# A change to a kernel

A Trainium2 kernel in raw Bass. Each change is traced through the code before it is run; then its result is given, and at the end why.

## The inputs

From the reference program:

~~~python
D_MODEL = 1024
BATCH = 1
SEQ = 512
DEPTH = 2
N_A_LAYERS = DEPTH // 2
N_B_LAYERS = DEPTH - N_A_LAYERS
D_SSM = D_MODEL
SSM_GROUP = 16
N_GROUPS = D_SSM // SSM_GROUP
STATE = 64
N_HEADS = 16
HEAD_DIM = 64
D_ATT = N_HEADS * HEAD_DIM
D_FF = 2816
CONV_W = 3
Q_BLOCK = 128
EPS = 1e-6
DT_MIN = 1e-3
DT_MAX = 1e-1
CTX_LEN = 256
GRID_W = 64
ROPE_BASE = 10000.0
GQA_HEADS = 8
GQA_KV_HEADS = 2
GQA_HEAD_DIM = 64
MLA_HEADS = 8
MLA_Q_RANK = 256
MLA_KV_RANK = 128
MLA_NOPE_DIM = 64
MLA_ROPE_DIM = 32
MLA_V_DIM = 64
ATTN_WIDTH = GQA_HEADS * GQA_HEAD_DIM + MLA_HEADS * MLA_V_DIM
ATTN_SPLITS = (GQA_HEADS * GQA_HEAD_DIM, GQA_KV_HEADS * GQA_HEAD_DIM, GQA_KV_HEADS * GQA_HEAD_DIM,
               MLA_Q_RANK, MLA_KV_RANK, MLA_ROPE_DIM, ATTN_WIDTH)
ATTN_IN = (GQA_HEADS + 2 * GQA_KV_HEADS) * GQA_HEAD_DIM + MLA_Q_RANK + MLA_KV_RANK + MLA_ROPE_DIM + ATTN_WIDTH
HY_WIDTH = D_MODEL
HY_ORDER = 2
HY_SHORT = 3
HY_BANDS = 16
HY_EMB = 1 + 2 * HY_BANDS
HY_FFN = 64
def setup_inputs(seed=0):
    out = dict(first_inputs(seed))
    for name, value in second_inputs(seed + 1).items():
        if name != "x":
            out[name + "_2"] = value
    return out
def setup_inputs(seed=0):
    import zlib
    import numpy as np
    out = dict(_drawn_inputs(seed))
    spreads = {}
    factors = {'norm_mix': 5.403,
     'norm_ffn': 2.794,
     'norm_kv': 5.363,
     'norm_final': 2.871,
     'ssm_a_re': 8.0,
     'ssm_b_re': 3.208,
     'ssm_b_im': 3.172,
     'ssm_c_re': 3.218,
     'ssm_c_im': 3.164,
     'ffn_conv_b': 8.0,
     'ctx_2': 3.129,
     'ada_b_2': 4.483,
     'norm_w_2': 4.952,
     'attn_q_norm_2': 8.0,
     'attn_k_norm_2': 8.0,
     'mla_q_norm_2': 8.0,
     'mla_kv_norm_2': 8.0,
     'hy_conv_b_2': 21.495,
     'hy_ffn_b1_2': 4.393,
     'hy_ffn_b2_2': 3.472,
     'hy_freq_2': 8.0}
    for name, (base, spread) in spreads.items():
        noise = np.random.default_rng([zlib.crc32(name.encode()), seed]).standard_normal(out[name].shape)
        drawn = base * np.exp(spread * noise) if base else spread * noise
        out[name] = __import__('jax').numpy.asarray(drawn.astype(out[name].dtype))
    for name, factor in factors.items():
        out[name] = (out[name] * factor).astype(out[name].dtype)
    return out
~~~

## The kernel

This version passes the check below. Parts that the changes do not touch are left out, as marked.

~~~python
from contextlib import ExitStack
import numpy as np
import concourse.bass as bass
from concourse import mybir
ALU = mybir.AluOpType
ACT = mybir.ActivationFunctionType
AX = mybir.AxisListType
F32 = mybir.dt.float32
F32R = mybir.dt.float32r
P = 128
D = 1024
KT = D // P
L = 512
LC = 256
LA = LC + L
F = 2816
FT = F // P
# ... lines 18 to 22 left out
HD = 64
# ... lines 24 to 26 left out
HALF = KT * P
HALVES = 2 * FT + 3 * KT
BIG = 29760
FB = L // 2
# ... lines 31 to 46 left out
def build(nc, A, out):
    ctx = ExitStack()
    with ctx:
        def sb(name, w):
            return ctx.enter_context(nc.sbuf_tensor(name, [P, w], F32))
        def sem(name):
            return ctx.enter_context(nc.semaphore(name))
# ... lines 54 to 56 left out
        sq = sb("sq", 4 * L)
        rms = sb("rms", L)
        scr = sb("scr", 4 * L)
        ada = sb("ada", 2 * 48)
        small = sb("small", 640)
        masks = ctx.enter_context(nc.sbuf_tensor("masks", [P, 2, P], mybir.dt.bfloat16))
        with nc.sbuf_tensor("Hb", [P, KT * L], F32) as Hb, nc.sbuf_tensor("ring", [P, SLOTS * PANEL], F32) as ring, \
# ... lines 64 to 74 left out
        ctx.enter_context(nc.sbuf_tensor("rest", [P, KT * L + SLOTS * PANEL + BIG], F32))
# ... lines 76 to 78 left out
        def mat(n):
            return mats[:, MATS[n] * P:(MATS[n] + 1) * P]
# ... lines 81 to 86 left out
        S = {n: sem(n) for n in (
            "consts_in", "x_in0", "x_in1", "x_in2", "x_in3", "ssm_in", "sq_ready", "sq_used", "h_ready", "x_ready",
            "dve_step", "act_step", "pool_step", "ssm_par_act", "ba_ready", "pw_ready", "hid_one", "d_in", "ada_in0",
            "ada_in1", "w_hi", "w_lo", "w_read", "h_raw", "yt_hi", "h_hi", "h_lo", "gate_hi", "ada_step",
            "ada_sums", "masks_ready", "ca_ready", "bbz_ready", "x_states", "k_diag", "t_zero", "t_in0", "t_in_pool0", "t_in1", "t_in_pool1", "t_in2", "t_in_pool2", "t_in3", "t_in_pool3",
            "conv_base", "silu_ready", "ln_ready", "sp_raw", "cum_done", "s_lat",
            "rn_ready", "ctx_ready", "lat_scaled", "x_normed", "sq_sum",
            "ks_hi", "ks_both", "qs_hi", "qs_both", "qs_last",
            "q_split", "k_split", "q_both0", "q_both1", "q_both2", "q_both3", "k_both",
            "w3_in", "conv_done", "lo_done", "k_rest", "q_low",
# ... lines 97 to 103 stand in the diff
            "arg_ready", "w3_mixed", "first_ready", "larger")}
        freed, filled, last_release, tile = [0] * 8, [0] * 8, [None] * 8, {}
        turn = [0]
        def take(pe, key, bank=None, n=1, release=None):
            if bank is None:
# ... lines 109 to 121 left out
        def ps(key, n=1):
            b = tile[key][0]
            return psum[:, b:b + n, :] if n > 1 else psum[:, b, :]
        def full(key):
            return bank_full[tile[key][0]], tile[key][1]
        def free(key):
            return tile[key][2]
        def fills(ins, key):
            ins.then_inc(bank_full[tile[key][0]], 1)
        def frees(ins, key):
            ins.then_inc(bank_free[tile[key][0]], 1)
# ... lines 133 to 174 left out
                              ("hy", 32), ("wo3", 8), ("end", 0)):
            HALVES_AT[name_] = n_
            n_ += count_
        def split_buf(name, k):
            return sq[:, (2 + k % 2) * L:(3 + k % 2) * L] if name == "nw1" else scr[:, (k % 4) * L:(k % 4 + 1) * L]
# ... lines 180 to 187 stand in the diff
        def values_read(n):
            p_ = n // 2
            return full(("o2", p_ // 2)) if p_ % 2 else (S["o2_part"], p_ // 2 + 1)
        block = ctx.enter_context(nc.Block())
        def bigv(at, w):
            return big[:, at:at + w]
# ... lines 194 to 198 left out
        BLOCKS, SIZE = 4, NC_ // 4
        AP = ring[:, 3 * PANEL:3 * PANEL + 2048].rearrange("p (a j r g) -> p a j r g", a=2, j=SIZE, r=2)
        LOCAL = bigv(P2 + 1536, 512).rearrange("p (a b r g) -> p a b r g", a=2, b=BLOCKS, r=2)
        ADDED = [sq[:, 1024 * i:1024 * i + 960].rearrange("p (j r g) -> p j r g", j=SIZE - 1, r=2) for i in range(2)]
        TURNED = rms[:, P:P + 192].rearrange("p (b r g) -> p b r g", b=BLOCKS - 1, r=2)
# ... lines 204 to 207 left out
        XST = bigv(XS, 65 * 64).rearrange("p (c r g) -> p c r g", c=65, r=2)
        CAR = bigv(CAO, 4608).rearrange("p (g j h) -> p g j h", g=GH, j=9)
        CAI = bigv(CAO + 4608, 4608).rearrange("p (g j h) -> p g j h", g=GH, j=9)
        BB = sq[:, 0:1024].rearrange("p (r g h) -> p r g h", r=2, g=GH)
# ... lines 212 to 228 left out
        H_PARTS = {"ffn0": (LATE_HI, LATE_LO), "kv": (LATE_HI, LATE_LO), "mix1": (HHI, HLO), "ffn1": (HHI, HLO),
# ... lines 230 to 262 left out
        KQ = [v[:, 3 * L:4 * L] for v in (scr, sq)]
# ... lines 264 to 267 left out
        LN_ = [scr[:, 0:ZW], sq[:, 0:ZW]]
# ... lines 269 to 273 left out
        SP_PARTS = ((512, ZW), (0, 512))
# ... lines 275 to 277 left out
        HA = bigv(0, KT * LA).rearrange("p (k t) -> p k t", k=KT)
        XC = Hb[:, 0:KT * LC].rearrange("p (k t) -> p k t", k=KT)
        LAT_HI = [f_hi[:, 6144 + k * L:6144 + (k + 1) * L] for k in range(KT)]
        LAT_LO = [v[:, at:at + L] for v, at in [(f_hi, 10240), (f_hi, 10752)] + [(f_lo, k * L) for k in range(5)] +
                  [(f_lo, 7680)]]
        QM = bigv(0, 4096).rearrange("p (h t) -> p h t", h=8)
# ... lines 284 to 297 stand in the diff
        ROPE = bigv(27648, 4 * L).rearrange("p (a t) -> p a t", a=4)
        KPE = Hb[:, 0:LA]
        QPE = [Hb[:, 1024 + g * L:1024 + (g + 1) * L] for g in range(2)]
        Z0 = bigv(0, 4096).rearrange("p (k t) -> p k t", k=KT)
        Z1 = bigv(4096, 4096).rearrange("p (k t) -> p k t", k=KT)
        Z2 = bigv(8192, 4096).rearrange("p (k t) -> p k t", k=KT)
        ZT = sq[:, :].rearrange("p (s n) -> p s n", s=4)
# ... lines 305 to 311 left out
        CS = scr[:, :].rearrange("p (a n) -> p a n", a=2)
        PD = bigv(26624, 2048)
        OCS = bigv(28672, 1024).rearrange("p (a n) -> p a n", a=2)
        SILU_G = (rms[:, 0:L], sq[:, 0:L])
# ... lines 316 to 328 left out
        HID = (sq[:, 0:512], bigv(28672, 512))
        EMB = bigv(29184, 512)
# ... lines 331 to 369 left out
        SUM_COLS = ffn_buf[:, 0:32 * (KT + 2)].rearrange("p (k n) -> p k n", k=KT + 2)
# ... lines 371 to 386 left out
        def _(pe):
# ... lines 388 to 395 left out
            def sum_product(o, w, v, first, last):
                for j in range(4):
                    i = pe.matmul(o[32 * j:32 * j + 32, 0:P], w, v[:, j * P:(j + 1) * P], start=first, stop=last,
                                  skip_group_check=True)
                return i
            def sums_before(name):
                o = take(pe, ("norm", name))
                pe.wait_ge(S["sq_sum"], sq_sums(name, KT - 2))
                ones = SUM_COLS[:, KT, :] if name == "nw0" else mat("ones")[:, 0:32]
# ... lines 405 to 412 left out
            def factor(name):
                def mid(t):
# ... lines 415 to 417 left out
                    if t == 1:
                        if name == "kv":
                            o = take(pe, ("rc", name))
                            pe.wait_ge(S["rn_ready"], WIDE_NORMS.index(name) + 1)
# ... lines 422 to 442 left out
            def spread(name):
# ... lines 444 to 446 left out
                pe.wait_ge(S["rn_ready"], WIDE_NORMS.index("nw0" if name == "final" else name) + 1)
# ... lines 448 to 454 left out
            def lin(name, w, nb, src, kts=KT, wait=None, n=L, ms=2, x_base=None, beside=None):
                for p_ in range(nb):
                    s, wp = panel(pe, w[p_][:, :], kts)
                    for m in range(ms):
                        key = (name, ms * p_ + m)
                        o = take(pe, key, release=x_release(x_base, ms * p_ + m))
                        for k in range(kts):
                            if wait and p_ == 0 and m == 0:
# ... lines 463 to 574 left out
            def lin_split(key_of, w, tiles, hi_wait, lo_wait, beside=None, x_base=None, h=(HHI, HLO), mid=None, row_last=False):
                h_of, l_of = [(lambda k, v=v: v[k] if isinstance(v, list) else v[:, k, :]) for v in h]
                for t in range(tiles):
                    key = key_of(t)
                    o = take(pe, key, release=x_release(x_base, t))
                    hi, lo = half_panel(pe, w[t][:, :], KT)
# ... lines 581 to 612 left out
            def ffn(l):
# ... lines 614 to 618 left out
                for m in range(KT):
                    key = (f"down{l}", m)
                    o = take(pe, key, release=x_release(8 + 16 * l, m))
                    for kc in range(3):
                        kn = min(KT, FT - KT * kc)
                        hi, lo = half_panel(pe, A[f"ffn_w_down{l}"][m][:, kc * HALF:kc * HALF + kn * P], kn)
# ... lines 625 to 646 left out
            for c in range(2):
                tiles = [take(pe, ("v", c, t)) for t in range(4)]
                for q in range(4):
                    hi, lo = half_panel(pe, A["kv_v"][4 * c + q][:, :], KT)
                    hi, lo = (w.rearrange("p k n -> p (k n)").rearrange("p (k n) -> p k n", k=2) for w in (hi, lo))
# ... lines 652 to 668 left out
            def scores(h):
# ... lines 670 to 680 left out
                for i in (1, 3, 2, 0):
# ... lines 682 to 685 left out
                    pe.matmul(zblk(o, i), KS[:, h, i * P:(i + 1) * P], Q_TWICE[h][:, i * P:L], start=i != 3, stop=False,
                              skip_group_check=True)
                    pe.matmul(zblk(o, i), K_ALONE[h % 2][i], Q_LOW[h // 2][:, i * P:L], start=False, stop=False,
                              skip_group_check=True)
                    m = pe.matmul(zblk(o, i)[:, 0:P], masks[:, 0, :], masks[:, 1, :], start=False, stop=False,
                                  skip_group_check=True)
# ... lines 692 to 694 left out
            def cumulate(h):
# ... lines 696 to 699 left out
                def tri(i, sp):
                    return pe.matmul(zblk(o, i), NEGTRI, sp[:, ZAT[i]:ZAT[i] + L - P * i], start=False, stop=True,
                                     skip_group_check=True)
# ... lines 703 to 720 left out
            def values(t, late):
# ... lines 722 to 731 left out
                for i in (1, 2, 3) if late else (0,):
                    for h in (2 * t, 2 * t + 1):
                        r = 64 * (h % 2)
                        m = pe.matmul(o[r:r + 64, i * P:L], VT[:, i, h * HD:(h + 1) * HD],
                                      WT[h % 4][:, ZAT[i]:ZAT[i] + L - P * i], start=i == 0, stop=i == 3,
                                      skip_group_check=True)
# ... lines 738 to 748 left out
            lin_split(lambda t: ("wo", t), A["attn_w_o"], 8, o_wait, o_wait, x_base=16, h=(LATE_HI, LATE_LO))
# ... lines 750 to 757 left out
            def keys(what, seg, src, n):
                wp, c0, c1 = {"ka": (kvp, 0, P), "ckv": (ckvp, 0, P), "kpe": (ckvp, P, 192)}[what]
                o = take(pe, (what, seg))
                for k in range(KT):
                    if what == "kpe":
                        r0 = 64 * (k % 2)
                        i = pe.matmul(o[r0:r0 + 64, 0:n], wp[:, k, c0:c1], src(k), start=k < 2, stop=k >= KT - 2,
                                      skip_group_check=True)
# ... lines 766 to 833 left out
            def sm_scores(n):
# ... lines 835 to 843 left out
                if n == 32:
                    pe.wait_ge(S["q_pe_in"], 128)
                    for t in range(4):
                        pe.wait_ge(*free(("qm", t)))
                        for seg in range(2):
                            pe.wait_ge(*free(("km", t, seg)))
                    pe.wait_ge(S["km_ready"], 8)
                qs = slice(qt * P, (qt + 1) * P)
                for c in range(2):
# ... lines 853 to 856 left out
                    else:
                        i = pe.matmul(o[:, c, 0:384], QM[0:96, h - 8, qs], KM[0:96, h - 8, ks], start=True, stop=True)
                fills(i, key)
            def sm_turn(n):
                for c in range(2):
# ... lines 862 to 870 stand in the diff
                t, q = p_ // 4, p_ % 2
                key = ("o2", p_ // 2)
                if q == 0:
                    take(pe, key, bank=6 + (p_ // 2) % 2)
                o = ps(key)
                if p_ == 0:
                    pe.wait_ge(*free(("va", 1)))
                    for m in range(6):
                        pe.wait_ge(*free(("vm", m)))
                for n in (2 * p_, 2 * p_ + 1):
                    for c in range(2):
                        pe.wait_ge(*free(("pt", n, c)))
                for m in range(6):
# ... lines 884 to 906 stand in the diff
                i_ = HID_BESIDE.index(m)
                o = take(pe, ("hid", i_))
                pe.wait_ge(*((S["hid_ready"], 1) if i_ else (S["hid_in"], 32)))
                w, h = (small[0:64, 64:128], HID[0][0:64, :]) if i_ else (small[0:33, 0:64], EMB[0:33, :])
                fills(pe.matmul(o[0:64, :], w, h, start=True, stop=True), ("hid", i_))
            enter_halves([full(("s", 39))])
            lin_split(lambda t: ("wo2", t), A["attn_w_out"], 8, lambda k: pe.wait_ge(S["g_hi"], k + 1),
# ... lines 914 to 916 left out
            pe.wait_ge(S["hid_one"], 1)
            pe.wait_ge(S["w3_mixed"], 8)
            pe.wait_ge(S["first_ready"], 3)
            def filter_norm(u):
# ... lines 921 to 923 left out
                for c in range(4):
                    i = pe.matmul(o[:, c:c + 1], FSUM[u % 2][:, c * P:(c + 1) * P], mat("ones")[:, 0:1], start=True, stop=True)
# ... lines 926 to 1010 left out
            lin_split(lambda t: (f"z{t // 8}" if t < 24 else "zg", t % 8), A["hy_in"], 32, h_hi_wait("nw1"), h_lo_wait("nw1"),
                      beside=convolve)
            lin_split(lambda t: ("wo3", t), A["hy_w_out"], 8, lambda k: pe.wait_ge(S["z_hi"], k + 1),
# ... lines 1014 to 1053 left out
        def _(act):
            steps = [0]
            def step(i):
                i.then_inc(S["act_step"], 1)
                steps[0] += 1
            def own():
                act.wait_ge(S["act_step"], steps[0])
            n_used, n_x = [0], [0]
            def norm(name, ready=None, then=None, mid=None):
# ... lines 1063 to 1065 left out
                if name in WIDE_NORMS[2:]:
                    act.wait_ge(*full(("rb", WIDE_NORMS[WIDE_NORMS.index(name) - 2])))
# ... lines 1068 to 1114 left out
            def root(name):
# ... lines 1116 to 1118 left out
                frees(act.activation(rows_of(name), ps(("norm", name))[:, 0:P], ACT.Sqrt,
                                     bias=col("eps") if name == "nw0" else eps, scale=1.0 / D), ("norm", name))
# ... lines 1121 to 1125 left out
            def context_root():
                act.wait_ge(*full(("norm", "ctx")))
                frees(act.activation(rows_of("ctx"), ps(("norm", "ctx"))[0:LC // 4, 0:P], ACT.Sqrt,
                                     bias=eps[0:LC // 4, :], scale=1.0 / D), ("norm", "ctx"))
# ... lines 1130 to 1150 left out
            for nb in range(4):
                for jt in range(2):
# ... lines 1153 to 1156 left out
                    for jj in range(2):
                        v = ps(key)[:, jj * 256:jj * 256 + 256].rearrange("p (g h) -> p g h", g=16)
                        i = act.activation(UTM[:, 16 * nb:16 * nb + 16, 2 * jt + jj, :], v, ACT.Copy,
                                           scale=R4[:, 2 * jt + jj:2 * jt + jj + 1])
# ... lines 1161 to 1206 left out
            def ffn(l):
# ... lines 1208 to 1216 left out
                def gate_hi(m):
                    act.wait_ge(*free((f"up{l}", 2 * m + 1)))
                    act.activation(FHI[:, m, :], SILU[:, m % 2, :], ACT.Copy).then_inc(S["gate_hi"], 1)
                for m in range(FT):
# ... lines 1221 to 1223 left out
                    act.activation(CONVG[:, m % 2, :], ZR[:, m % 2, :], ACT.Identity,
                                   bias=col(f"conv{l}", 3 * FT + m), scale=col(f"conv{l}", 2 * FT + m)) \
# ... lines 1226 to 1253 left out
            def key_parts(t):
                act.wait_ge(*free(("k", t)))
                for h in (2 * t, 2 * t + 1):
                    act.activation(KS[half(h), h, :], KQ[t % 2][half(h), :], ACT.Copy).then_inc(S["ks_hi"], 1)
# ... lines 1258 to 1271 left out
            for t in range(8):
                split_hi(HALVES_AT["q"] + t + 2)
                act.wait_ge(*free(("q", t)))
                for h in (2 * t, 2 * t + 1):
                    act.activation(Q_TWICE[h][half(h), :], KQ[t % 2][half(h), :], ACT.Copy).then_inc(S["qs_hi"], 1)
            def softplus(h):
# ... lines 1278 to 1287 left out
                for q, (lo, hi) in enumerate(SP_PARTS):
                    if h >= 1:
                        weights(h - 1, q)
                    act.activation(LN_[b][:, lo:hi], LN_[b][:, lo:hi], ACT.Ln, bias=1.0).then_inc(S["ln_ready"], 1)
            def weights(h, q):
# ... lines 1293 to 1295 left out
                lo, hi = SP_PARTS[q]
# ... lines 1297 to 1322 left out
            def lat_parts(ks):
                for k in ks:
                    act.wait_ge(S["h_ready"], 8 + k + 1)
                    act.activation(LAT_HI[k], HA[:, k, LC:LA], ACT.Copy).then_inc(S["lat_hi"], 1)
# ... lines 1327 to 1331 left out
            def small_squares(i):
# ... lines 1333 to 1337 left out
                for k, s in enumerate(src):
                    act.activation(sq[:, k * L:k * L + n], s, ACT.Square).then_inc(S["sq_ready"], 1)
# ... lines 1340 to 1361 left out
            act.activation(KPE[64:128, 0:LC], ps(("kpe", 0))[0:64, 0:LC], ACT.Copy).then_inc(S["kpe_half"], 1)
            evac(("ckv", 1), CKV[:, LC:LA])
# ... lines 1364 to 1366 left out
            act.activation(KPE[64:128, LC:LA], ps(("kpe", 1))[0:64, :], ACT.Copy).then_inc(S["kpe_half"], 1)
# ... lines 1368 to 1373 left out
            for i in range(8):
                if i < 6:
                    split_hi(n_lat + 8 + i)
                if i < 3:
                    small_root(6 + i)
# ... lines 1379 to 1391 stand in the diff
            for t in range(6):
# ... lines 1393 to 1402 stand in the diff
                    act.wait_ge(*values_read(n - 4))
                for c in range(1 + (n % 2 == 0)):
                    evac(("pt", n, c), PT[n % 4][:, 3 * c:3 * c + 3, :],
                         src=ps(("pt", n, c))[:, 0:384].rearrange("p (s n) -> p s n", s=3))
            def gated_hi(t):
                act.wait_ge(*free(("o2", 2 * t + 1)))
                if t == 0:
                    act.wait_ge(S["km_ready"], 8)
# ... lines 1411 to 1419 stand in the diff
                    gated_hi(GATED_AT.index(n))
                if n in (45, 47):
                    split_hi(HALVES_AT["wo2"] + (n - 45) // 2)
            gated_hi(7)
            def hidden(i):
                act.wait_ge(S["arg_ready"], 2 + i)
                act.activation(HID[i][0:64, :], ARG[0:64, :], ACT.Sin).then_inc(S["hid_ready"], 1)
# ... lines 1427 to 1438 left out
            def spectrum_odd(u, f):
                act.wait_ge(S["spec_used"], 2 * u + f)
                for a in (1, 3):
                    evac(("fs", u, f, a), scr[:, (a // 2) * 512:(a // 2) * 512 + 512])
# ... lines 1443 to 1477 left out
            def z_hi(k):
                act.wait_ge(S["gate2"], k + 1)
                act.activation(H_PARTS["wo3"][0][k], Z0[:, k, :], ACT.Copy).then_inc(S["z_hi"], 1)
            for n in range(32):
                w, t = n // 8, n % 8
                split_hi(n0 + n + 2)
                if w < 3:
                    act.wait_ge(*full((f"z{w}", t)))
                    act.activation((Z0, Z1, Z2)[w][:, t, :], ps((f"z{w}", t)), ACT.Identity,
                                   bias=col("hyb", 8 * w + t), scale=col("hyw", 24 + 8 * w + t)) \
# ... lines 1488 to 1512 left out
        def _(pool):
            steps = [0]
            def step(i):
                i.then_inc(S["pool_step"], 1)
                steps[0] += 1
            def own():
                pool.wait_ge(S["pool_step"], steps[0])
# ... lines 1520 to 1534 left out
            for hf in range(2):
                pool.dma_start(scr[16 * hf:16 * hf + 16, 0:GH], A["ssm_d"][:, hf * GH:(hf + 1) * GH]).then_inc(S["d_in"], 16)
# ... lines 1537 to 1543 left out
            step(pool.tensor_tensor(eye, mat("ident")[0:32, 0:16], mat("ident")[0:32, 16:32], ALU.add))
# ... lines 1545 to 1580 left out
            def other_half(sig, h, dst, src):
                pool.dma_start(dst[half(h + 1), :], src[half(h), :]).then_inc(S[sig], 16)
# ... lines 1583 to 1618 left out
            for n in range(HALVES):
# ... lines 1620 to 1622 left out
                if n == 2 * FT + 5:
                    pool.wait_ge(*full(("up1", 2 * FT - 1)))
                    pool.dma_start(XC[:, :, :], A["ctx"][:, :, :]).then_inc(S["ctx_in"], 16)
            pool.wait_ge(S["x_ready"], 32)
            pool.wait_ge(*full(("norm", "nw0")))
            pool.dma_start(ROPE[:, :, :], A["rope"][:, :, :]).then_inc(S["rope_in"], 16)
# ... lines 1629 to 1635 left out
            for t in range(4):
                for a in range(2):
                    own_, other = slice(64 * a, 64 * a + 64), slice(64 - 64 * a, 128 - 64 * a)
                    pool.wait_ge(S["q_split"], 4 * t + 2 * a + 2)
                    pool.dma_start(QS[other, 2 * t + a, :], Q_REST[own_, t, :]).then_inc(S[f"q_both{t}"], 16)
# ... lines 1641 to 1655 stand in the diff
            pool.wait_ge(*full(("o2", 15)))
            pool.dma_start(W3[0:65, :], A["hy_w3"][:, :]).then_inc(S["w3_in"], 16)
            pool.dma_start(DEC[:, :, :], A["decay"][:, :, :]).then_inc(S["dec_in"], 16)
            for t in range(6):
                split_lo(HALVES_AT["wo2"] + t + 2)
            for t in range(8):
                pool.wait_ge(*full(("wo2", t)))
            pool.dma_start(DFT[:, :], A["dft"][:, :]).then_inc(S["dft_in"], 16)
# ... lines 1664 to 1682 left out
        def _(dve):
            steps = [0]
            def step(i):
                i.then_inc(S["dve_step"], 1)
                steps[0] += 1
            def own():
                dve.wait_ge(S["dve_step"], steps[0])
            TT, TS, STT = dve.tensor_tensor, dve.tensor_scalar, dve.scalar_tensor_tensor
            def inv_rms(name):
                _, n, _, _ = norm_src(name)
                dve.wait_ge(*free(("norm", name)))
                if name in WIDE_NORMS:
                    dve.reciprocal(rows_of(name), rows_of(name)).then_inc(S["rn_ready"], 1)
# ... lines 1696 to 1702 left out
            def norm(name, gain, dst, shift=None, sig="h_ready"):
                src, n, _, _ = norm_src(name)
                r = inv_rms(name)
                for k, s in enumerate(src):
                    if shift is None:
                        STT(dst(k), s, gain(k), r, ALU.mult, ALU.mult).then_inc(S[sig], 1)
                    else:
                        step(STT(dst(k), s, gain(k), r, ALU.mult, ALU.mult))
                        if k:
                            dve.wait_ge(S["dve_step"], steps[0] - 1)
                            TS(dst(k - 1), dst(k - 1), shift(k - 1), None, ALU.add).then_inc(S[sig], 1)
                if shift is not None:
                    own()
                    TS(dst(k), dst(k), shift(k), None, ALU.add).then_inc(S[sig], 1)
# ... lines 1717 to 1759 left out
            for w in (1, 2, 4):
                lo = slice(1, 1 + w)
                hi = slice(1 + w, 1 + 2 * w)
# ... lines 1763 to 1802 left out
            dve.reciprocal(rows_of("mix0"), rows_of("mix0")).then_inc(S["rn_ready"], 1)
# ... lines 1804 to 1820 left out
            dve.tensor_copy(masks[:, 0, :], mat("ident")).then_inc(S["masks_ready"], 1)
# ... lines 1822 to 1832 left out
            for w in (1, 2, 4, 8):
                lo, hi = slice(0, w), slice(w, 2 * w)
# ... lines 1835 to 1873 left out
            for hf in range(2):
                gs = slice(16 * hf, 16 * hf + 16)
                for b in range(1, BLOCKS):
                    last, turned = XST[:, SIZE * b - 1, :, gs], TURNED[:, b - 1, :, gs]
# ... lines 1878 to 1915 left out
            def rest(name, k):
                hi, lo = H_PARTS[name]
# ... lines 1918 to 2034 left out
            def ffn(l):
# ... lines 2036 to 2042 left out
                def gate_lo(m):
                    dve.wait_ge(S["gate_hi"], FT * l + m + 1)
                    TT(flo(l, m), SILU[:, m % 2, :], FHI[:, m, :].bitcast(F32), ALU.subtract).then_inc(S["lo_done"], 1)
# ... lines 2046 to 2073 left out
                def finish(m):
# ... lines 2075 to 2078 left out
                    if m == 5:
                        dve.wait_ge(*free(("norm", "ctx")))
                        dve.reciprocal(rows_of("ctx"), rows_of("ctx")).then_inc(S["rn_ready"], 1)
                    for k in (1, 2, 3) if m == 4 else (m - 1,) if m > 4 else ():
                        add_square("nw0", k)
                    if m == 6:
                        dve.wait_ge(*full(("rb", "ctx")))
                        for k in range(KT):
# ... lines 2087 to 2089 left out
                            TS(XC[:, k, :], XC[:, k, :], adac(0, 0, k, 1), None, ALU.add).then_inc(S["ctx_ready"], 1)
# ... lines 2091 to 2138 left out
            dve.tensor_copy(NEGTRI, mat("negtri")).then_inc(S["neg_ready"], 1)
            dve.tensor_copy(NEGONES, mat("negones")).then_inc(S["neg_ready"], 1)
            for h in range(HEADS + 3):
                if h < HEADS:
                    for q, (lo, hi) in enumerate(SP_PARTS):
# ... lines 2144 to 2146 left out
                        STT(sp, z, 0.0, sp, ALU.max, ALU.add).then_inc(S["sp_raw"], 1)
# ... lines 2148 to 2150 left out
                        dve.tensor_copy(SPH[:, lo:hi], sp).then_inc(S["sp_hi"], 1)
                        dve.wait_ge(S["sp_hi"], n)
                        TT(SPL[:, lo:hi], sp, SPH[:, lo:hi].bitcast(F32), ALU.subtract).then_inc(S["sp_lo"], 1)
# ... lines 2154 to 2162 left out
            dve.reciprocal(rows_of("nw0"), rows_of("nw0")).then_inc(S["rn_ready"], 1)
# ... lines 2164 to 2171 left out
            for k in range(KT):
                dve.wait_ge(S["lat_hi"], k + 1)
                TT(LAT_LO[k], HA[:, k, LC:LA], LAT_HI[k].bitcast(F32), ALU.subtract).then_inc(S["lat_lo"], 1)
# ... lines 2175 to 2177 left out
            for name in SMALL_NORMS:
                o = [QA[:, int(name[2]), :]] if name[0:2] == "q_" else outs[name]
                gname = "qn" if name[0:2] == "q_" else gains[name]
                norm(name, lambda k: col(gname, k), lambda k: o[k], sig="qkv_ready")
                if name in ("cq", "cl"):
                    seg = ("cq", "cl").index(name)
                    half_, n = (KPE[64:128, 0:LC], KPE[64:128, LC:LA])[seg], (LC, L)[seg]
                    dve.wait_ge(S["kpe_half"], seg + 1)
                    dve.wait_ge(*full(("kpe", seg)))
                    frees(TT(half_, ps(("kpe", seg))[64:128, 0:n], half_, ALU.add), ("kpe", seg))
            dve.wait_ge(S["qkv_ready"], len(SMALL_NORMS) + 1)
            dve.wait_ge(S["rope_in"], 16)
            for t in (4, 0, 1, 2, 3):
                key = ("rot", t)
                q = QA[:, t, :] if t < 4 else KA2[:, LC:LA]
                rt = scr[:, (t % 2) * L:(t % 2 + 1) * L]
                dve.wait_ge(*full(key))
                frees(TT(rt, ps(key), ROPE[:, 1, :], ALU.mult), key)
                step(TT(q, q, ROPE[:, 0, :], ALU.mult))
                own()
                dve.wait_ge(*free(key))
                step(TT(q, q, rt, ALU.add))
                own()
                for a in range(2):
# ... lines 2202 to 2216 stand in the diff
            def rope_key():
                k_, turned = KPE[64:96, LC:LA], scr[64:96, 0:L]
                dve.wait_ge(*free(("kpe", 1)))
                step(TT(turned, KPE[96:128, LC:LA], ROPE[96:128, 3, :], ALU.mult))
                step(TT(k_, k_, ROPE[64:96, 2, :], ALU.mult))
                own()
# ... lines 2223 to 2242 stand in the diff
                    dve.wait_ge(*values_read(n - 4))
                dve.wait_ge(*full(key))
                frees(dve.tensor_copy(PT[n % 4][:, 3:6, :], ps(key)[:, 0:384].rearrange("p (s n) -> p s n", s=3)), key)
            def sm_gate(hp):
                t, key = hp // 2, ("o2", hp)
                g, o = G2[:, t, (hp % 2) * FB:(hp % 2 + 1) * FB], ps(key)
# ... lines 2249 to 2257 stand in the diff
                TT(HLO[:, t, :], G2[:, t, :], HHI[:, t, :].bitcast(F32), ALU.subtract).then_inc(S["g_lo"], 1)
# ... lines 2259 to 2275 stand in the diff
                a = ARG[0:64, :]
                kq = sq[0:64, 1024:1536]
                frees(TS(a, ps(("hid", i_))[0:64, :], col("fw", 1 + i_, 64), col("fw", 0, 64), ALU.add, ALU.mult),
                      ("hid", i_))
                dve.wait_ge(*free(("hid", i_)))
                step(TS(kq, a, 1.0 / TWO_PI, None, ALU.mult))
                own()
                step(TS(kq, kq, ROUND, None, ALU.add))
                own()
                step(TS(kq, kq, -ROUND, None, ALU.add))
                own()
                for cst in (PI_HI, PI_MID, PI_LO):
                    step(STT(a, kq, -cst, a, ALU.mult, ALU.add))
                    own()
                TS(a, a, PI_SAFE, -PI_SAFE, ALU.min, ALU.max).then_inc(S["arg_ready"], 1)
            def hidden(m):
                if m - 1 in HID_BESIDE:
                    hidden_arg(HID_BESIDE.index(m - 1))
                if m in (4, 6):
                    dve.wait_ge(S["w3_in"], 16)
                    for u in (m - 4, m - 3):
                        f, b, a = FORTH[u][0:65, :], BACKW[u][0:65, :], APART[u][0:65, :]
                        TT(a, f, b, ALU.subtract).then_inc(S["w3_mixed"], 1)
                        dve.wait_ge(S["w3_mixed"], 2 * u + 1)
                        TT(f, f, b, ALU.add).then_inc(S["w3_mixed"], 1)
                if m == 7:
                    dve.memset(EMB[0:65, 0:2 * P], 0.0).then_inc(S["first_ready"], 1)
                    dve.wait_ge(S["first_ready"], 1)
                    dve.wait_ge(S["hid_ready"], 2)
                    dve.wait_ge(S["hid_one"], 1)
                    for i, sign in enumerate((-1.0, 1.0)):
                        TS(FIRST[i][0:65, 0:1], HID[1][0:65, 0:1], sign, None, ALU.mult).then_inc(S["first_ready"], 1)
# ... lines 2308 to 2322 left out
            def decay(u):
# ... lines 2324 to 2330 left out
                for d, t in FILTERS:
# ... lines 2332 to 2334 left out
                    if (u, d, t) == (0, 1, 0):
                        dve.wait_ge(*free(("norm", "nw1")))
                        dve.reciprocal(rows_of("nw1"), rows_of("nw1")).then_inc(S["rn_ready"], 1)
# ... lines 2338 to 2470 left out
def _constants():
# ... lines 2472 to 2488 left out
    def ang(p, quarter):
        inv = (f(10000.0) ** (-np.arange(quarter, dtype=f) / f(quarter))).astype(f)
# ... lines 2491 to 2511 left out
    emb = np.concatenate([tl, np.cos(wl * bands), -np.sin(wl * bands)], axis=-1).astype(f)
# ... lines 2513 to 2569 left out
    two = lambda v: np.concatenate([v, v])[:, None]
# ... lines 2571 to 2596 left out
~~~

## The check

Each version is built for the chip and then run in the instruction-level simulator with its race detector on. The run must end, and the outputs must be finite and agree with the reference within bounds. A version can fail by a data race, a semaphore race, a deadlock, NaN or inf, wrong values, a read of memory that it has not written, or a refusal by the build. The simulator fills memory that was never written with NaN and refuses most reads of bytes that still belong to an earlier tile. The race detector takes semaphore waits and drains, with what follows from them, as order. Queue order serves between TensorE's matmuls and transposes, except in the row-tile case below; on another engine it does not order a compute instruction's write after an earlier compute instruction's read, whatever the distance. It also counts as data races, when nothing orders them, two engines on one PSUM bank and 32-partition quadrant, reads included; two matmuls from different row tiles of one tiling mode into one bank and quadrant; and two Pool instructions in which different Q7 cores both read or both write the same 16 partitions, the cores being counted from each operand's start partition. A wait on an engine's compute instruction covers its earlier compute instructions. Most reads of SBUF or PSUM bytes last written under another tensor's name are refused, padding included.

## Change 1, to the kernel above

~~~diff
--- before.py
+++ after.py
@@ -97,7 +97,7 @@
             "v_read",
             "neg_ready", "lat_hi", "lat_lo", "g_hi", "g_lo", "z_hi", "z_lo", "sp_hi", "sp_lo", "k_zeroed", "k_alone0", "k_alone1",
             "cols_in", "bc_in",
-            "diag", "o2_part",
+            "row_inv", "scaled", "o2_part",
             "rope_in", "roped", "q_pe_in", "km_ready", "neg_max", "hid_in", "hid_ready", "dec_in", "absr", "abs_used", "abs_sum",
             "evod", "spec_out", "spec_in", "spec_read", "spec_used", "yw", "cs_ready",
             "zs_ready", "z_ready", "gate2", "out_done", "ctx_in", "dft_in", "result_out", "kpe_ready", "kpe_half", "qkv_ready",
@@ -180,8 +180,7 @@
         NW1_ROWS = ((0, 1, 2), (3, 4, 5), (6, 7))
         SPLIT_AT = {n: KT * i for i, n in enumerate(("ffn0", "kv", "mix1", "ffn1", "nw1"))}
         FACTOR_LATER = ("ffn0", "kv", "ffn1")
-        def sm_scale(n):
-            return (HD ** -0.5) if n < 32 else 96 ** -0.5
+        HEAD_SCALE, MLA_SCALE = HD ** -0.5, 96 ** -0.5
         GATED_AT = (32, 34, 36, 38, 48, 56, 64)
         def sm_head(n):
             return 2 * (n // 8) + n % 2, (n // 2) % 4
@@ -284,14 +283,14 @@
         KH, KL = (f_hi[:, at:at + 2 * LA].rearrange("p (h t) -> p h t", h=2) for at in (4096, 4096 + 2 * LA))
         QS = h_lo[:, :].rearrange("p (h t) -> p h t", h=8)
         Q_REST = h_hi[:, 2048:4096].rearrange("p (k t) -> p k t", k=4)
-        PR = [sq[:, 0:LA], sq[:, LA:2 * LA], bigv(4096 + 4 * LA, LA)]
+        PR = [sq[:, 0:LA], sq[:, LA:2 * LA], bigv(4096 + 4 * LA, LA), scr[:, 1024:1024 + LA]]
+        ROW_INV = small[:, 616:624]
         QA = Hb[:, 2048:4096].rearrange("p (k t) -> p k t", k=4)
         KM = bigv(7936, 8 * LA).rearrange("p (h t) -> p h t", h=8)
         G2 = bigv(14080, 4096).rearrange("p (k t) -> p k t", k=KT)
         VA = bigv(18176, 6 * P).rearrange("p (s n) -> p s n", s=6)
         VM = bigv(18944, 6 * L).rearrange("p (s n) -> p s n", s=6)
         PT = [bigv(22016 + LA * i, LA).rearrange("p (s n) -> p s n", s=6) for i in range(4)]
-        DIAG = scr[:, 1024:2048].rearrange("p (b n) -> p b n", b=8)
         KA2 = bigv(25088, LA)
         CQ = bigv(25856, 2 * L).rearrange("p (k t) -> p k t", k=2)
         CKV = bigv(26880, LA)
@@ -862,9 +861,9 @@
                     key = ("pt", n, c)
                     o = take(pe, key, bank=4 + c)
                     if c == 0:
-                        pe.wait_ge(*free(("s", n)))
+                        pe.wait_ge(S["scaled"], n + 1)
                     for t in range(3):
-                        i = pe.transpose(o[:, t * P:(t + 1) * P], PR[n % 3][:, (3 * c + t) * P:(3 * c + t + 1) * P],
+                        i = pe.transpose(o[:, t * P:(t + 1) * P], PR[n % 4][:, (3 * c + t) * P:(3 * c + t + 1) * P],
                                          mat("ident"))
                     fills(i, key)
             def sm_values(p_):
@@ -884,23 +883,19 @@
                     for a in range(2):
                         h = 2 * t + a
                         v = VA[:, m, a * 64:a * 64 + 64] if h < 8 else VM[:, m, (h - 8) * 64:(h - 7) * 64]
-                        pe.matmul(o[64 * a:64 * a + 64, q * P:(q + 1) * P], v, PT[(2 * p_ + a) % 4][:, m, :],
+                        i = pe.matmul(o[64 * a:64 * a + 64, q * P:(q + 1) * P], v, PT[(2 * p_ + a) % 4][:, m, :],
                                   start=m == 0, stop=m == 5, skip_group_check=True)
-                for a in range(2):
-                    pe.wait_ge(S["diag"], 2 * p_ + a + 1)
-                    i = pe.matmul(o[64 * a:64 * a + 64, (2 + q) * P:(3 + q) * P], mat("ones")[:, 0:64],
-                                  DIAG[:, (2 * p_ + a) % 8, :], start=True, stop=True, skip_group_check=True)
                 if q:
                     fills(i, key)
                 else:
                     i.then_inc(S["o2_part"], 1)
-            for n in range(64 + 4):
+            for n in range(64 + 5):
                 if n < 64:
                     sm_scores(n)
-                if n >= 5 and n % 2 == 1:
-                    sm_values((n - 5) // 2)
-                if 2 <= n < 66:
-                    sm_turn(n - 2)
+                if n >= 6 and n % 2 == 0:
+                    sm_values((n - 6) // 2)
+                if 3 <= n < 67:
+                    sm_turn(n - 3)
             def hidden(m):
                 if m not in HID_BESIDE:
                     return
@@ -1379,13 +1374,13 @@
                     if i < 2:
                         small_squares(7 + i)
                 evac(("gate", i), G2[:, i, :], func=ACT.Silu)
-            def two_heads(key, first, second, n):
+            def two_heads(key, first, second, n, scale=1.0):
                 act.wait_ge(*full(key))
-                step(act.activation(first, ps(key)[0:64, 0:n], ACT.Copy))
-                own()
-                frees(act.activation(second, ps(key)[64:128, 0:n], ACT.Copy), key)
+                step(act.activation(first, ps(key)[0:64, 0:n], ACT.Copy, scale=scale))
+                own()
+                frees(act.activation(second, ps(key)[64:128, 0:n], ACT.Copy, scale=scale), key)
             for t in range(4):
-                two_heads(("qm", t), QM[0:64, 2 * t, :], QM[0:64, 2 * t + 1, :], L)
+                two_heads(("qm", t), QM[0:64, 2 * t, :], QM[0:64, 2 * t + 1, :], L, MLA_SCALE)
             for t in range(4):
                 for seg, (a, b) in enumerate(((0, LC), (LC, LA))):
                     two_heads(("km", t, seg), KM[0:64, 2 * t, a:b], KM[0:64, 2 * t + 1, a:b], b - a)
@@ -1393,10 +1388,10 @@
                 evac(("vm", t), VM[:, t, :])
             def sm_exp(n):
                 act.wait_ge(S["neg_max"], n + 1)
-                if n >= 3:
-                    act.wait_ge(*full(("pt", n - 3, 1)))
-                frees(act.activation(PR[n % 3].rearrange("p (a k) -> p a k", a=2), ps(("s", n), 2)[:, :, 0:384],
-                                     ACT.Exp, bias=small[:, 576 + n % 4:577 + n % 4], scale=sm_scale(n),
+                if n >= 4:
+                    act.wait_ge(*full(("pt", n - 4, 1)))
+                frees(act.activation(PR[n % 4].rearrange("p (a k) -> p a k", a=2), ps(("s", n), 2)[:, :, 0:384],
+                                     ACT.Exp, bias=small[:, 576 + n % 4:577 + n % 4],
                                      accum_out=small[:, 580 + n % 4:581 + n % 4]), ("s", n))
             def sm_evac(n):
                 if n >= 4:
@@ -1411,9 +1406,9 @@
                     act.wait_ge(S["q_split"], 16)
                     act.wait_ge(S["q_pe_in"], 128)
                 act.activation(HHI[:, t, :], G2[:, t, :], ACT.Copy).then_inc(S["g_hi"], 1)
-            for n in range(64 + 2):
-                if n >= 2:
-                    sm_evac(n - 2)
+            for n in range(64 + 3):
+                if n >= 3:
+                    sm_evac(n - 3)
                 if n < 64:
                     sm_exp(n)
                 if n in GATED_AT:
@@ -1641,15 +1636,25 @@
             pool.wait_ge(S["kpe_ready"], 1)
             pool.wait_ge(*free(("kpe", 0)))
             pool.wait_ge(*free(("kpe", 1)))
-            for h in range(8):
-                pool.tensor_copy(KM[64:96, h, :], KPE[64:96, :]).then_inc(S["km_ready"], 1)
-            for g in range(2):
-                pool.wait_ge(S["roped"], g + 1)
-                for j in range(4):
-                    pool.dma_start(QM[64:96, 4 * g + j, :], QPE[g][32 * j:32 * j + 32, :]).then_inc(S["q_pe_in"], 16)
-            pool.dma_start(small[0:64, 0:128], A["hy_w12"][:, :]).then_inc(S["hid_in"], 16)
-            pool.dma_start(EMB[0:33, :], A["emb"][:, :]).then_inc(S["hid_in"], 16)
-            pool.memset(HID[1][64:65, :], 1.0).then_inc(S["hid_one"], 1)
+            def sm_weights(n):
+                pool.wait_ge(S["row_inv"], n + 1)
+                pool.tensor_scalar(PR[n % 4], PR[n % 4], ROW_INV[:, n % 8:n % 8 + 1], 1.0, ALU.mult, ALU.mult) \
+                    .then_inc(S["scaled"], 1)
+            for n in range(64):
+                sm_weights(n)
+                if n < 16 and n % 2 == 0:
+                    pool.tensor_copy(KM[64:96, n // 2, :], KPE[64:96, :]).then_inc(S["km_ready"], 1)
+                elif n < 16:
+                    j = n // 2
+                    pool.wait_ge(S["roped"], j // 4 + 1)
+                    pool.dma_start(QM[64:96, j, :], QPE[j // 4][32 * (j % 4):32 * (j % 4) + 32, :]) \
+                        .then_inc(S["q_pe_in"], 16)
+                elif n == 16:
+                    pool.dma_start(small[0:64, 0:128], A["hy_w12"][:, :]).then_inc(S["hid_in"], 16)
+                elif n == 18:
+                    pool.dma_start(EMB[0:33, :], A["emb"][:, :]).then_inc(S["hid_in"], 16)
+                elif n == 20:
+                    pool.memset(HID[1][64:65, :], 1.0).then_inc(S["hid_one"], 1)
             pool.wait_ge(S["hid_one"], 1)
             for i in range(2):
                 split_lo(HALVES_AT["wo2"] + i)
@@ -2202,15 +2207,21 @@
                     rr = slice(64 * a, 64 * a + 64)
                     v, hi, lo, sig = (QA[rr, t, :], QS[rr, 2 * t + a, :], Q_REST[rr, t, :], "q_split") if t < 4 else \
                         (KA2[rr, :], KH[rr, a, :], KL[rr, a, :], "k_split")
-                    dve.tensor_copy(hi, v).then_inc(S[sig], 1)
+                    if t < 4:
+                        TS(hi, v, HEAD_SCALE, None, ALU.mult).then_inc(S[sig], 1)
+                    else:
+                        dve.tensor_copy(hi, v).then_inc(S[sig], 1)
                     dve.wait_ge(S[sig], 2 * a + 1 + (4 * t if t < 4 else 0))
-                    TT(lo, v, hi.bitcast(F32), ALU.subtract).then_inc(S[sig], 1)
+                    if t < 4:
+                        STT(lo, v, HEAD_SCALE, hi.bitcast(F32), ALU.mult, ALU.subtract).then_inc(S[sig], 1)
+                    else:
+                        TT(lo, v, hi.bitcast(F32), ALU.subtract).then_inc(S[sig], 1)
             def rope_queries(g):
                 turned = scr[:, g * L:(g + 1) * L]
                 dve.wait_ge(*full(("qpe", g)))
                 dve.wait_ge(*full(("qturn", g)))
-                frees(TT(QPE[g], ps(("qpe", g)), ROPE[:, 2, :], ALU.mult), ("qpe", g))
-                frees(TT(turned, ps(("qturn", g)), ROPE[:, 3, :], ALU.mult), ("qturn", g))
+                frees(STT(QPE[g], ps(("qpe", g)), MLA_SCALE, ROPE[:, 2, :], ALU.mult, ALU.mult), ("qpe", g))
+                frees(STT(turned, ps(("qturn", g)), MLA_SCALE, ROPE[:, 3, :], ALU.mult, ALU.mult), ("qturn", g))
                 dve.wait_ge(*free(("qpe", g)))
                 dve.wait_ge(*free(("qturn", g)))
                 TT(QPE[g], QPE[g], turned, ALU.add).then_inc(S["roped"], 1)
@@ -2223,20 +2234,15 @@
                 TT(k_, k_, turned, ALU.add).then_inc(S["kpe_ready"], 1)
             def sm_max(n):
                 dve.wait_ge(*full(("s", n)))
-                mx = small[:, 588 + n % 4:589 + n % 4]
-                step(dve.tensor_reduce(mx, ps(("s", n), 2)[:, :, 0:384], AX.XY, ALU.max))
-                own()
                 if n >= 4:
                     dve.wait_ge(*free(("s", n - 4)))
-                TS(small[:, 576 + n % 4:577 + n % 4], mx, -sm_scale(n), None, ALU.mult).then_inc(S["neg_max"], 1)
+                dve.tensor_reduce(small[:, 576 + n % 4:577 + n % 4], ps(("s", n), 2)[:, :, 0:384], AX.XY, ALU.max,
+                                  negate=True).then_inc(S["neg_max"], 1)
             def sm_inv(n):
                 dve.wait_ge(*free(("s", n)))
-                inv = small[:, 616 + n % 8:617 + n % 8]
-                step(dve.reciprocal(inv, small[:, 580 + n % 4:581 + n % 4]))
-                own()
                 if n >= 8:
-                    dve.wait_ge(*values_read(n - 8))
-                TS(DIAG[:, n % 8, :], mat("ident"), inv, None, ALU.mult).then_inc(S["diag"], 1)
+                    dve.wait_ge(S["scaled"], n - 7)
+                dve.reciprocal(ROW_INV[:, n % 8:n % 8 + 1], small[:, 580 + n % 4:581 + n % 4]).then_inc(S["row_inv"], 1)
             def sm_evac(n):
                 key = ("pt", n, 1)
                 if n >= 4:
@@ -2249,9 +2255,7 @@
                 dve.wait_ge(*full(key))
                 if hp % 2 == 0:
                     dve.wait_ge(*free(("gate", t)))
-                step(TT(g, o[:, 0:FB], g, ALU.mult))
-                own()
-                frees(TT(g, o[:, FB:2 * FB], g, ALU.mult), key)
+                frees(TT(g, o[:, 0:FB], g, ALU.mult), key)
             def gated_lo(t):
                 dve.wait_ge(S["g_hi"], t + 1)
                 dve.wait_ge(*full(("s", 31)))
@@ -2259,17 +2263,17 @@
             for g in range(2):
                 rope_queries(g)
             rope_key()
-            for n in range(64 + 6):
+            for n in range(64 + 7):
                 if n < 64:
                     sm_max(n)
-                if 2 <= n < 66 and n % 2 == 1:
-                    sm_evac(n - 2)
                 if 1 <= n <= 64:
                     sm_inv(n - 1)
-                if n >= 9 and n % 4 == 1:
-                    sm_gate((n - 9) // 4)
-                if n - 2 in GATED_AT:
-                    gated_lo(GATED_AT.index(n - 2))
+                if 3 <= n < 67 and n % 2 == 0:
+                    sm_evac(n - 3)
+                if n >= 10 and n % 4 == 2:
+                    sm_gate((n - 10) // 4)
+                if n - 3 in GATED_AT:
+                    gated_lo(GATED_AT.index(n - 3))
             gated_lo(7)
             def hidden_arg(i_):
                 dve.wait_ge(*full(("hid", i_)))
~~~

### Trace

1. Hunks in order.
- Semaphores: `diag` is replaced by `row_inv` and `scaled`.
- `sm_scale` becomes the constants `HEAD_SCALE` and `MLA_SCALE`.
- `PR` gains a fourth slot, `scr[:, 1024:1024 + LA]`; `ROW_INV = small[:, 616:624]` is new; `DIAG` goes.
- PE `sm_turn` waits for `scaled` n+1 and reads `PR[n % 4]`.
- PE `sm_values` loses the DIAG matmuls and the `diag` wait; `i` is the last value matmul; the loop has 69 trips, turn lag 3, values lag 6.
- ACT `two_heads` takes a scale, used for `qm`.
- ACT `sm_exp` uses four slots and no scale; the evac lag is 3.
- Pool: new `sm_weights` scales `PR` in place, and the KM copies, QM DMAs, `hid_in` DMAs and memset are interleaved with it.
- DVE: the q split and `rope_queries` are scaled.
- DVE: `sm_max` is one reduce with `negate=True`; `sm_inv` writes `ROW_INV`.
- DVE: `sm_gate` has one product; the loop has 71 trips with new lags.

2. Arithmetic. The GQA queries carry 0.125 in `hi` and in `lo = v*scale - hi`. MLA rows 0:64 are scaled in `two_heads`, rows 64:96 through both `QPE` and `turned`. The Exp then computes score minus max. Partitions of `PR` are queries, so `ROW_INV[:, n % 8]` normalises each row before the transpose. `sm_gate` reads `o[:, 0:FB]`, columns 0:256, which q = 0 and 1 fill. The values agree.

3. Legality. The Pool `tensor_scalar` has only SBUF operands, all starting at partition 0. The `STT` in `rope_queries` takes one PSUM input. The Copy with an immediate scale has no pointer operand. On `negate=True` for `tensor_reduce` the Trainium skill does not say; this stays a small build risk.

4. Coverage and progress. PE values run for n = 6..68, p = 0..31; turns n = 3..66 give 0..63. DVE evac at even n = 4..66 gives odd 1..63; ACT evacuates both halves for even n. Gates at n = 10..70 give hp 0..15. On PE trip n, `sm_turn(n-3)` needs `scaled` n-2, which needs `row_inv` n-2, from DVE trip n-2, which needs scores(n-2) and exp(n-3). ACT exp(n-3) follows evac(n-6), needing turn(n-6) at PE trip n-3. All lie earlier. `gated_hi(3)` at ACT trip 38 needs gate(7) at DVE trip 38, needing scores(38) and values(15) at PE trip 36. `gated_hi(6)` at 64 needs gate(13) at DVE trip 62. No cycle appears.

5. Pool progress. `km_ready` reaches 8 at n = 14 and `q_pe_in` 128 at n = 15; PE needs both at scores(32). `roped` is raised before the DVE loop. Nothing blocks.

6. `PR` slots 0 to 2. Exp(n) writes after `full(("pt", n-4, 1))`, which follows `scaled` n-3 through the PE wait, so both the Pool write and the transposes of n-4 are done. Pool reads after `row_inv` n+1, raised after `free(("s", n))`. The chain is complete.

7. `PR[3]` is `scr` columns 1024:1792, inside the old DIAG range 1024:2048. The `rt` and `turned` views use columns 0:1024. The first writer is now ACT exp(3), after `neg_max` 4, which covers all earlier DVE work. Part of the earlier Pool use of `scr` is in lines left out.

8. `ROW_INV` slot n%8: `dve.wait_ge(S["scaled"], n - 7)` at n = 8 asks for 1, the Pool read of weights(0). That wait closes it. The bias column 576+n%4 is rewritten after `free(("s", n-4))`, as its reader exp(n-4) requires.

9. The row-sum column `small[:, 580 + n % 4]`. Exp(n) writes it as `accum_out`; `sm_inv(n-4)` read it. Is that read ordered before the write? Exp(4) waits for `neg_max` 5, raised by max(4) on DVE trip 4. Inv(0) ran on DVE trip 1, earlier, and a wait on an engine's compute instruction covers its earlier compute ones. No race.

10. Neighbours on Pool: different Q7 cores on the same 16 partitions. `pool.tensor_copy(KM[64:96, n // 2, :], KPE[64:96, :])` starts at partition 64. Counted from the start partition, core 0 handles 64:80 and core 1 handles 80:96, for both read and write. `sm_weights` starts at partition 0 with 128 partitions: core 4 reads and writes 64:80, core 5 80:96. So different cores both read and both write the same 16 partitions. The rule as stated speaks of partitions, not bytes.

11. Order between them. Trip 0: weights(0), then the copy for h = 0 with no wait between. The Trainium skill page "GPSIMD Engine Reference" states that consecutive Pool instructions are not a barrier between cores: a core starts the next instruction when its own share ends. Cores 0 and 1 can start the copy while cores 4 and 5 still scale partitions 64:96. In the other direction weights(1) waits for `row_inv` 2, from inv(1), which follows exp(1) and max(2); scores(2) precedes turn(0) on PE, so nothing there passes through `km_ready` or `scaled`. Both pairs are unordered by any semaphore or drain. Before the change the eight copies stood together with one core mapping, and the nearest full-width Pool work came behind waits, including `pool.wait_ge(S["hid_one"], 1)` after the memset at partition 64. The memset `HID[1][64:65, :]` at n = 20 repeats the pattern for writes: core 0 on partition 64 directly after weights(20).

12. `HID[1]` and `EMB` placement. `HID[1]` is big 28672:29184 and `EMB` 29184:29696, within `ROPE` 27648:29696. They are now written later than before, behind `row_inv` 17 and up, which covers the DVE rope reads. `small[0:64, 0:128]` is likewise later. These close.

13. Removed waits. The `diag` wait went with its matmuls; `values_read(n - 8)` guarded DIAG only. `take` for ("s", n) and the bank release are in lines left out. The `own()` calls removed in `sm_max` guarded `mx`, now unused. Consecutive gates write disjoint halves of `G2`.

14. Weighing. Values, counts and the PR, ROW_INV and bias chains close. The one open finding is steps 10 and 11: the full-width Pool scaling next to the partition-64 copy, with no wait, on every schedule, at trip 0 of the Pool loop. If the detector applied the rule only to overlapping bytes, the version would pass, since PR, KM and KPE are separate. As the rule is worded, the forecast is a data race between weights(0) and the first KM copy.

Verdict before the run: it fails with a data race (chance of passing: 42 in 100).

### Result

The version failed with a data race.

~~~text
RaceCondition: Serialization hazard (Pool instruction with Q7 core 4 reading SBUF partitions 64-79 then Pool instruction with Q7 core 0 reading SBUF partitions 64-79): the earlier instruction is Pool instruction #406 and engine Pool is only synchronized with Pool instructions through #393 when the current instruction issues; two Q7 cores both reading, or both writing, the same 16 SBUF partitions at the same time can corrupt data and hang the Pool engine (seen on trn2 hardware). Make the Pool engine wait for the earlier instruction's completion before it issues the current one.
Earlier instruction:
I-14813 :  PL TensorScalarPtr wait:S[row_inv]>=1 out=[dt.float32@sq_set:[[2048, 128], [1, 768]]] in=[dt.float32@sq_set:[[2048, 128], [1, 768]], dt.float32@small_set+616:[[640, 128], [1, 1]], 1] op0=AluOpType.mult reverse0=False op1=AluOpType.mult reverse1=False apply_transpose=False is_tensor_scalar_addr=False is_scalar_tensor_tensor=False is_tensor_tensor_scan=False negate_second_output=False  update:S[scaled]++1
Current instruction:
I-14814 :  PL TensorCopy out=[dt.float32@big_set+1912576:[[29760, 32], [1, 768]]] in=[dt.float32@Hb_set+262144:[[4096, 32], [1, 768]]]  update:S[km_ready]++1
~~~

## Trying a fix

Steps 10 and 11 found this fault: #406 is `sm_weights(0)`, where core 4 reads partitions 64-79, and the `TensorCopy` behind it reads them with core 0. A repair needs Pool waits on `scaled` before, and `km_ready` after, each copy; the `hid_one` memset needs the same.

~~~diff
--- before.py
+++ after.py
@@ -1644,5 +1644,7 @@
                 sm_weights(n)
                 if n < 16 and n % 2 == 0:
+                    pool.wait_ge(S["scaled"], n + 1)
                     pool.tensor_copy(KM[64:96, n // 2, :], KPE[64:96, :]).then_inc(S["km_ready"], 1)
+                    pool.wait_ge(S["km_ready"], n // 2 + 1)
                 elif n < 16:
                     j = n // 2
@@ -1655,5 +1657,7 @@
                     pool.dma_start(EMB[0:33, :], A["emb"][:, :]).then_inc(S["hid_in"], 16)
                 elif n == 20:
+                    pool.wait_ge(S["scaled"], n + 1)
                     pool.memset(HID[1][64:65, :], 1.0).then_inc(S["hid_one"], 1)
+                    pool.wait_ge(S["hid_one"], 1)
             pool.wait_ge(S["hid_one"], 1)
             for i in range(2):
~~~

Each partition-64 instruction now starts after the preceding scaling has completed, and the next scaling starts after that instruction has completed. The counts are n + 1 for `scaled`, n // 2 + 1 for `km_ready` and 1 for `hid_one`, all raised by Pool itself beforehand, so no cycle arises. The remaining risk is a second fault behind the first, for example in earlier users of `scr` or in the later `split_lo` order, which rest on left-out lines. Chance of passing: 77 in 100.

The patched version passed the check.

The run confirms that no race, deadlock or wrong value remains under the check; the patched version was not run on a chip. The patch cures the fault and gives up the overlap of the copies and the memset with neighbouring scalings. The memset hunk was not run alone; the rule calls for it, since `sm_weights(20)` and `sm_weights(21)` write partition 64 with core 4 and the memset writes it with core 0. The `hid_one` wait after the loop is now redundant but harmless. The forecast's doubts about `scr` and `split_lo` guessed at left-out lines.

## Why change 1 failed

The deciding rule comes from the check: cores are counted from each operand's start partition, and different cores may not both read, or both write, the same 16 partitions unordered, whichever tensors are involved.

Before the change the eight copies stood together with one core mapping, and the `hid_one` wait ordered them before `split_lo`; part of the earlier Pool work is left out.

The message reports corruption and hangs on trn2, and the Trainium skill's "GPSIMD Engine Reference" agrees that consecutive Pool instructions are no barrier.

The trace in hindsight. Steps 10 and 11 decided it. The result settles step 14's doubt: the rule goes by partitions, not bytes. The patched version keeps `negate=True` and the scalings, which settles steps 2 and 3 for the build and simulator. The further pairs of step 11, copy against weights(1) and weights(20) against the memset, are closed in the patched version; their failure alone was not run. The trace missed the memset against weights(21), which the patch also closes. Steps 7 and 13, and step 11's account of Pool work before the copies, rested on left-out lines.

To carry over. When a change interleaves Pool compute instructions whose operands start at different partitions, map the Q7 cores from each start partition. Where different cores both read, or both write, the same 16 partitions, check that the later instruction is ordered behind the earlier one's completion, by a wait, a drain or a chain through another engine, even if the tensors are unrelated. Check the instruction in front and the one behind.
